# A change to a kernel

A Trainium2 kernel in raw Bass. Each change is traced through the code before it is run; then its result is given, and at the end why.

## The inputs

From the reference program:

~~~python
D_MODEL = 1024
BATCH = 1
SEQ = 2048
DEPTH = 1
DEC_BATCH = 1
DEC_SEQ = 64
PAST_LEN = 512
CHUNK = 64
D_MIX = D_MODEL
D_SSD = D_MIX // 2
P_SSD = 64
H_SSD = D_SSD // P_SSD
G_SSD = 2
HG_SSD = H_SSD // G_SSD
N_STATE = 64
CONV_W = 4
D_CONV = D_SSD + 2 * G_SSD * N_STATE
D_ATT = D_MIX - D_SSD
HD_ATT = 64
H_ATT = D_ATT // HD_ATT
Q_BLOCK = 128
D_IN = D_SSD + D_CONV + H_SSD + 3 * D_ATT + H_ATT
N_EGROUPS = 4
EXPERTS_PER_GROUP = 4
N_EXPERTS = N_EGROUPS * EXPERTS_PER_GROUP
TOP_K = 2
D_EXPERT = D_MODEL // 2
MOE_BLOCK = 256
EPS = 1e-6
NEG_BIG = -1e30
kernel_name = 'hymba_ssd_fox_hmoe_stream_step'
~~~

The reference program's inputs, by name, type and shape:

~~~text
x_prompt: float32 [1, 2048, 1024]
x_sample: float32 [1, 64, 1024]
c_prompt: float32 [1, 1024]
c_sample: float32 [1, 1024]
cache_k: float32 [1, 1, 512, 8, 64]
cache_v: float32 [1, 1, 512, 8, 64]
cache_logf: float32 [1, 1, 512, 8]
state_conv: float32 [1, 1, 3, 768]
state_ssm: float32 [1, 1, 8, 64, 64]
norm1_w: float32 [1, 1024]
w_ada: float32 [1, 1024, 6144]
b_ada: float32 [1, 6144]
w_in: float32 [1, 1024, 2832]
conv_w: float32 [1, 4, 768]
conv_b: float32 [1, 768]
dt_bias: float32 [1, 8]
a_log: float32 [1, 8]
d_skip: float32 [1, 8]
ssd_norm_w: float32 [1, 512]
f_bias: float32 [1, 8]
attn_norm_w: float32 [1, 512]
w_out: float32 [1, 1024, 1024]
norm2_w: float32 [1, 1024]
w_rg: float32 [1, 1024, 4]
b_rg: float32 [1, 4]
w_re: float32 [1, 4, 1024, 4]
b_re: float32 [1, 4, 4]
w_gate: float32 [1, 16, 1024, 512]
w_up: float32 [1, 16, 1024, 512]
w_down: float32 [1, 16, 512, 1024]
final_norm_w: float32 [1024]
w_ada_f: float32 [1024, 2048]
b_ada_f: float32 [2048]
~~~

## The kernel

This version passes the check below. Parts that the changes do not touch are left out, as marked.

~~~python
from contextlib import ExitStack
import concourse.bass as bass
from concourse import mybir
F32 = mybir.dt.float32
F32R = mybir.dt.float32r
I32 = mybir.dt.int32
U32 = mybir.dt.uint32
ACT = mybir.ActivationFunctionType
ALU = mybir.AluOpType
AX = mybir.AxisListType
P = 128
D = 1024
KD = D // P
SEQ = 2048
DEC = 64
PAST = 512
NT_P = SEQ // P
NT = NT_P + 1
NT_K = NT + PAST // P
TP = NT * P
TK = NT_K * P
H = 8
HD = 64
NST = 64
DS = 512
# ... lines 26 to 28 left out
CA = DS + DC
C_DT = CA
C_Q = C_DT + H
C_F = C_Q + 3 * DS
WA = CA + 2 * H
WB = 3 * DS
NE = 16
NG = 4
FE = 512
# ... lines 38 to 44 left out
def stage_semaphores(nc, ctx, prefix):
# ... lines 46 to 50 left out
    def sem(name):
        handles.append(nc.alloc_semaphore(prefix + name))
        return handles[-1]
# ... lines 54 to 80 left out
        sb = lambda n, s, d=F32: ctx.enter_context(nc.sbuf_tensor(n, s, d))
# ... lines 82 to 88 left out
        sem = stage_semaphores(nc, ctx, "m_")
# ... lines 90 to 94 left out
        ps = [ctx.enter_context(nc.psum_tensor(f"mod_ps{i}", [P, 512], F32)) for i in range(3)]
        wsrc = a["w_ada"][0].rearrange("(k p) n -> p k n", p=P)
        wfsrc = a["w_ada_f"].rearrange("(k p) n -> p k n", p=P)
        row = lambda x: x.rearrange("(j p) -> j p", p=P)
        block = ctx.enter_context(nc.Block())
        load, round_hi, take_lo, split = load_split_weights(ctx, nc, sem, "wa", chunks, w_hi, w_lo, WA)
# ... lines 101 to 190 left out
    loaded = [sem(f"stage_loaded{s}") for s in range(2)]
# ... lines 192 to 194 left out
    def load(sp):
        for k in range(KD):
            if k >= 2:
                sp.wait_ge(split, k - 1)
            for lo, hi, src in chunks[k]:
                sp.dma_start(stage[:, k % 2, lo:hi], src).then_inc(loaded[k % 2], 16)
# ... lines 201 to 213 left out
def ssd_weights(nc, ctx, a):
    chunks = [[(0, CA + H, a["w_in"][0][k * P:(k + 1) * P, 0:CA + H]),
               (CA + H, WA, a["w_in"][0][k * P:(k + 1) * P, C_F:C_F + H])] for k in range(KD)]
    return chunks, [ctx.enter_context(nc.sbuf_tensor(n, [P, KD, WA], F32R)) for n in ("wa_hi", "wa_lo")]
def ssd_branch(nc, c, a, weights):
    GW = WA // 3
    with ExitStack() as ctx:
        sb = lambda n, s, d=F32: ctx.enter_context(nc.sbuf_tensor(n, s, d))
        sem = stage_semaphores(nc, ctx, "a_")
# ... lines 223 to 241 left out
        pb = lambda n, w: ctx.enter_context(nc.psum_tensor(n, [P, w], F32))
        p_h, p_zx, p_xs, p_s, p_y = pb("p_h", 1024), pb("p_zx", 1536), pb("p_xs", 512), pb("p_s", 512), pb("p_y", 512)
# ... lines 244 to 323 left out
        def _(pe):
# ... lines 325 to 394 left out
            def ssm_out(tiles):
                pe.wait_ge(st_ready, tiles + 1)
                pe.wait_ge(y_ready, tiles + 1)
                for g in range(2):
                    for j in range(2):
                        at = (2 * g + j) * P
# ... lines 401 to 418 left out
        def _(act):
# ... lines 420 to 484 left out
            def ssm_out(n):
# ... lines 486 to 488 left out
                for g in range(2):
                    cols = slice(g * NST, (g + 1) * NST)
# ... lines 491 to 519 left out
        def _(dve):
# ... lines 521 to 540 left out
            def step(i, nxt=True, front=True, back=True, group=0):
                if nxt and not back:
                    mean_square(i)
                if back:
# ... lines 545 to 549 left out
                    for t in range(CW):
                        for q in range(NC):
                            w = c.vcol[:, V_CW + NC * t + q:V_CW + NC * t + q + 1]
                            src = xraw[:, q, t:t + P]
# ... lines 554 to 589 left out
                if back:
# ... lines 591 to 603 left out
                    for g in range(2):
                        rows = slice(g * NST, (g + 1) * NST)
# ... lines 606 to 608 left out
                    for g in range(2):
                        rows = slice(g * NST, (g + 1) * NST)
# ... lines 611 to 615 left out
                    for g in range(2):
                        rows = slice(g * NST, (g + 1) * NST)
# ... lines 618 to 620 left out
                if front:
# ... lines 622 to 643 left out
                    rows = slice(0, P)
                    if isinstance(i, int) and i == LAST:
                        dve.memset(dt[DEC:P, :], 0.0)
                        dve.memset(dA[DEC:P, :], 0.0)
                        rows = slice(0, DEC)
# ... lines 649 to 667 left out
            for g in range(2):
                rows = slice(g * NST, (g + 1) * NST)
# ... lines 670 to 673 left out
def qkv_weights(nc, ctx, a):
    chunks = [[(0, WB, a["w_in"][0][k * P:(k + 1) * P, C_Q:C_Q + WB])] for k in range(KD)]
    return chunks, [ctx.enter_context(nc.sbuf_tensor(n, [P, KD, WB], F32R)) for n in ("wb_hi", "wb_lo")]
def forget_sums(nc, c, a, chunks, w_hi, w_lo):
    with ExitStack() as ctx:
        sb = lambda n, s, d=F32: ctx.enter_context(nc.sbuf_tensor("f_" + n, s, d))
        sem = stage_semaphores(nc, ctx, "f_")
        ones, F = sb("ones", [H, TK]), sb("sum", [H, TK])
        hi, lo = sb("hi", [H, TK], F32R), sb("lo", [H, TK], F32R)
        cl, clt = sb("cl", [P, PAST // P, H]), sb("clt", [H, PAST])
        ps = ctx.enter_context(nc.psum_tensor("f_ps", [P, PAST], F32))
        ps_f = ctx.enter_context(nc.psum_tensor("f_psf", [P, NT_K * H], F32))
        cl_loaded, cl_T, ones_set, cl_out, scanned, neg_ready, hi_ready, lo_ready, f_T, stored = map(sem, (
            "cl_loaded", "cl_T", "ones_set", "cl_out", "scanned", "neg_ready", "hi_ready", "lo_ready", "f_T", "stored"))
        block = ctx.enter_context(nc.Block())
        load, round_hi, take_lo, split = load_split_weights(ctx, nc, sem, "wb", chunks, w_hi, w_lo, WB)
# ... lines 690 to 712 left out
        def _(dve):
# ... lines 714 to 717 left out
            dve.tensor_tensor_scan(F[:, 0:SEQ], ones[:, 0:SEQ], c.logf_t[:, 0:SEQ], 0.0, ALU.mult, ALU.add).then_inc(scanned, 1)
            dve.wait_ge(cl_out, 1)
            dve.tensor_tensor_scan(F[:, TP:TK], ones[:, TP:TK], clt[:], 0.0, ALU.mult, ALU.add).then_inc(scanned, 1)
            dve.wait_ge(scanned, 2)
            dve.tensor_tensor_scan(F[:, SEQ:TP], ones[:, SEQ:TP], c.logf_t[:, SEQ:TP], F[:, TK - 1:TK], ALU.mult, ALU.add).then_inc(scanned, 1)
# ... lines 723 to 731 left out
def qkv_projection(nc, c, a, weights):
    N2 = 2 * P
    with ExitStack() as ctx:
        sb = lambda n, s, d=F32: ctx.enter_context(nc.sbuf_tensor("b_" + n, s, d))
        sem = stage_semaphores(nc, ctx, "b_")
# ... lines 737 to 747 left out
        NCH = SEQ // N2
        src_k = lambda t, n=2: a["cache_k"][0, 0, t * P:(t + n) * P].rearrange("(t p) h d -> p t (h d)", p=P)
        @block.sync
        def _(sp):
            def load_h(n, s, first=False, tiles=2):
                if not first:
                    sp.wait_ge(v_done, n * 2 - 2)
                for dst, src in ((h_hi, c.h_hi), (h_lo, c.h_lo)):
                    sp.dma_start(dst[:, s, 0:tiles].bitcast(F32).rearrange("p t k m -> p t (k m)"),
                                 src[bass.ds(n * 2, tiles)].rearrange("t p d -> p t d")).then_inc(h_loaded[s], 16)
            def store(n, tiles=2, cache=None):
                tok = bass.ds(n * N2, tiles * P) if cache is None else slice(TP + cache * P, TP + cache * P + N2)
                w = tiles * P
                qrows = lambda t: t.rearrange("(j p) t -> p j t", p=P)
                sp.wait_ge(lo_ready, n * 1 + 1)
                for t, dq, dk in ((qk_hi, c.q_hi, c.k_hi), (qk_lo, c.q_lo, c.k_lo)):
                    if cache is None:
                        sp.dma_start(qrows(dq)[:, :, tok], t[:, 0:4, 0:w].bitcast(F32)).then_inc(qk_stored, 16)
                    sp.dma_start(qrows(dk)[:, :, tok], t[:, 4:8, 0:w].bitcast(F32)).then_inc(qk_stored, 16 if cache is None else 32)
                if cache is None:
                    sp.wait_ge(v_out, n * 2 + 2)
                    if tiles == 2:
                        kd = a["k_prompt"][0, 0, tok].rearrange("(t p) h d -> p t (h d)", p=P)
                        vd = a["v_prompt"][0, 0, tok].rearrange("(t p) h d -> p t (h d)", p=P)
                        ks, vs = k_rows[:], v[:]
                    else:
                        kd, vd = (a[x][0, 0].rearrange("p h d -> p (h d)") for x in ("k_sample", "v_sample"))
                        ks, vs = k_rows[0:DEC, 0], v[0:DEC, 0]
                    sp.dma_start(vd, vs).then_inc(rows_stored, 16)
                    sp.dma_start(c.v[bass.ds(n * 2, tiles)].rearrange("t p d -> p t d"), v[:, 0:tiles]).then_inc(rows_stored, 16)
                    sp.wait_ge(k_out, n * 1 + 1)
                    sp.dma_start(kd, ks).then_inc(rows_stored, 16)
# ... lines 780 to 788 left out
            store(NCH, tiles=1)
            for m in range(2):
                if m:
                    sp.wait_ge(kT_done, NCH + 1 + m)
                else:
                    sp.wait_ge(rows_stored, 48 * (NCH + 1))
                sp.dma_start(k_rows[:], src_k(2 * m)).then_inc(cache_loaded, 16)
                store(NCH + 1 + m, cache=2 * m)
            sp.wait_ge(qk_stored, 64 * (NCH + 3))
            sp.wait_ge(rows_stored, 48 * (NCH + 1))
        @block.tensor
        def _(pe):
            def chunk(n, s, loaded, first=False):
                pe.wait_ge(h_loaded[s], loaded)
                for j in range(8):
                    if not first or j >= 4:
                        pe.wait_ge(col_out, n * 8 + j - 3)
                    cols = slice(j * P, (j + 1) * P)
                    for k in range(KD):
                        last = product3(pe, banks[j % 4][:, 0:N2].rearrange("p (t m) -> p t m", m=P), w_hi[:, k, cols], w_lo[:, k, cols],
# ... lines 809 to 820 left out
                for t in range(2):
                    for j in range(4):
                        last = pe.transpose(banks[6 + t][:, j * P:(j + 1) * P], qk[:, 4 + j, t * P:(t + 1) * P], c.ident[:])
                last.then_inc(kT_done, 1)
            chunk(0, 0, 32, first=True)
            chunk(1, 1, 32)
            with pe.Fori(1, NCH // 2) as m:
                for s in range(2):
                    chunk(m * 2 + s, s, m * 32 + 32)
            chunk(NCH, 0, 32 * (NCH // 2 + 1))
            for m in range(2):
                n = NCH + 1 + m
                pe.wait_ge(cache_loaded, 16 * (m + 1))
                pe.wait_ge(k_out, n)
                for t in range(2):
                    for j in range(4):
                        last = pe.transpose(banks[6 + t][:, j * P:(j + 1) * P], k_rows[:, t, j * P:(j + 1) * P], c.ident[:])
                last.then_inc(kT_done, 1)
        @block.scalar
        def _(act):
            def round_qk(n, first=False, cache=False):
# ... lines 842 to 847 left out
                act.activation(qk_hi[:], qk[:], ACT.Copy).then_inc(hi_ready, 1)
            def chunk(n, first=False):
                for j in range(8):
# ... lines 851 to 854 left out
                    act.activation(qk[:, j, :], banks[j % 4][:, 0:N2], ACT.Copy, scale=HD ** -0.5 if j < 4 else 1.0).then_inc(col_out, 1)
                for t in range(2):
# ... lines 857 to 859 left out
                    act.activation(v[:, t, :], banks[4 + t][:], ACT.Copy).then_inc(v_out, 1)
                round_qk(n, first)
                act.wait_ge(kT_done, n * 1 + 1)
                for t in range(2):
                    last = act.activation(k_rows[:, t, :], banks[6 + t][:], ACT.Copy)
                last.then_inc(k_out, 1)
            chunk(0, first=True)
            with act.Fori(1, NCH + 1) as n:
                chunk(n)
            for m in range(2):
                n = NCH + 1 + m
                act.wait_ge(kT_done, n + 1)
                act.wait_ge(lo_ready, n)
                for t in range(2):
                    last = act.activation(qk[:, 4:8, t * P:(t + 1) * P], banks[6 + t][:].rearrange("p (j m) -> p j m", m=P), ACT.Copy)
                last.then_inc(k_out, 1)
                round_qk(n, cache=True)
        @block.vector
        def _(dve):
            def chunk(n):
                dve.wait_ge(hi_ready, n * 1 + 1)
                dve.tensor_tensor(qk_lo[:], qk[:], qk_hi[:].bitcast(F32), ALU.subtract).then_inc(lo_ready, 1)
            with dve.Fori(0, NCH + 3) as n:
                chunk(n)
# ... lines 884 to 1147 stand in the diff
    with ExitStack() as ctx:
        sb = lambda n, s, d=F32: ctx.enter_context(nc.sbuf_tensor("d_" + n, s, d))
        sem = stage_semaphores(nc, ctx, "d_")
        w_hi, w_lo = sb("w_hi", [P, KD, D], F32R), sb("w_lo", [P, KD, D], F32R)
        wr = sb("wr", [P, KD, R])
        mix, mixn, junk = sb("mix", [P, D]), sb("mixn", [P, D]), sb("junk", [P, D])
        st = sb("st", [P, 12])
        m32 = sb("m32", [P, KD, P])
        m_hi, m_lo = sb("m_hi", [P, 2, KD, P], F32R), sb("m_lo", [P, 2, KD, P], F32R)
        rows = sb("rows", [P, 2, 3, D])
        x, x2, h2 = sb("x", [P, 2, D]), sb("x2", [P, D]), sb("h2", [P, D])
        hT, lgT = sb("hT", [P, KD, P]), sb("lgT", [R, P])
        p_m = ctx.enter_context(nc.psum_tensor("d_pm", [P, 1024], F32))
        p_o = ctx.enter_context(nc.psum_tensor("d_po", [P, 1024], F32))
        p_t = ctx.enter_context(nc.psum_tensor("d_pt", [P, 1024], F32))
        p_l = ctx.enter_context(nc.psum_tensor("d_pl", [P, 512], F32))
        p_lt = ctx.enter_context(nc.psum_tensor("d_plt", [P, 512], F32))
        (mix_loaded, small_loaded, ssq, ms, ln, rs, mixn_ready, mT_done, m32_act, m32_dve, hi_ready, lo_ready, prod_done,
         gated, x2_ready, x2_stored, ssq2, ms2, ln2, rs2, h2_scaled, h2_ready, h2_stored, hT_done, hT_act, hT_dve, lg_done, lg_out,
# ... lines 1167 to 1171 left out
        chunks = [[(0, D, a["w_out"][0][k * P:(k + 1) * P, :])] for k in range(KD)]
        block = ctx.enter_context(nc.Block())
        load, round_hi, take_lo, split = load_split_weights(ctx, nc, sem, "wd", chunks, w_hi, w_lo, D)
        LAST = NT - 1
        def steps(step):
            def run(eng):
                for t in range(-2, 4):
                    step(t, t % 2, t // 2)
                with eng.Fori(2, (NT - 3) // 2) as m:
# ... lines 1181 to 1187 left out
        def wait(eng, s, n):
            if not (isinstance(n, int) and n <= 0):
                eng.wait_ge(s, n)
        @block.sync
        def _(sp):
            def load_mix(i):
                wait(sp, mixn_ready, i)
                sp.dma_start(mix[:], c.mix[bass.ds(i, 1)].rearrange("o p d -> (o p) d")).then_inc(mix_loaded, 16)
            def load_x(i, s):
# ... lines 1197 to 1200 left out
                else:
                    sp.dma_start(x[:, s], a["x_prompt"][0, bass.ds(i * P, P), :]).then_inc(x_loaded[s], 16)
            def step(t, s, pair):
# ... lines 1204 to 1209 left out
                if is_tile(t - 1):
                    sp.wait_ge(x2_ready, t)
                    sp.dma_start(c.x2[bass.ds(t * 1 - 1, 1)].rearrange("o p d -> (o p) d"), x2[:]).then_inc(x2_stored, 16)
                    sp.wait_ge(h2_ready, t)
                    sp.dma_start(c.h2[bass.ds(t * P - P, P), :], h2[:]).then_inc(h2_stored, 16)
            load_mix(0)
            load(sp)
# ... lines 1217 to 1220 left out
            for g in range(2):
                for r, m in enumerate((M_G1, M_SC2, M_SH2)):
                    sp.dma_start(rows[:, g, r, :], mod_row(c, g, m)).then_inc(small_loaded, 16)
            steps(step)(sp)
# ... lines 1225 to 1227 left out
        def _(pe):
            def turn(i):
# ... lines 1230 to 1232 left out
                for k in range(KD):
                    last = pe.transpose(p_m[:, k * P:(k + 1) * P], mixn[:, k * P:(k + 1) * P], c.ident[:])
                last.then_inc(mT_done, 1)
            def product(i, s, half):
                wait(pe, gated, i * 2 - 1 + half)
                cols = slice(half * 512, (half + 1) * 512)
                for k in range(KD):
                    if half == 0 and k % 4 == 0:
# ... lines 1241 to 1257 left out
            def turn_logits(i):
                pe.wait_ge(lg_out, i + 1)
                wait(pe, lg_ready, i)
                pe.sem_inc(lg_turning, 1)
                pe.transpose(p_lt[:, 0:R], lgT[:], c.ident[0:R, 0:R]).then_inc(lgT_done, 1)
# ... lines 1263 to 1280 left out
        def _(act):
# ... lines 1282 to 1284 left out
            def root2(i):
# ... lines 1286 to 1288 left out
                act.activation(st[:, 11:12], st[:, 10:11], ACT.Exp, scale=-0.5).then_inc(rs2, 1)
# ... lines 1290 to 1295 left out
            def round_m(i, s):
                wait(act, prod_done, i * 2 - 2)
                act.wait_ge(m32_act, i + 1)
                act.activation(m_hi[:, s, 0:4, :], m32[:, 0:4, :], ACT.Copy).then_inc(hi_ready, 1)
                act.wait_ge(m32_dve, i + 1)
                act.activation(m_hi[:, s, 4:8, :], m32[:, 4:8, :], ACT.Copy).then_inc(hi_ready, 1)
            def scale(i):
                act.wait_ge(mix_loaded, i * 16 + 16)
                for half in range(2):
                    cols = slice(half * DS, (half + 1) * DS)
# ... lines 1306 to 1310 left out
                act.activation(st[:, 6:8], st[:, 4:6], ACT.Exp, scale=-0.5).then_inc(rs, 1)
# ... lines 1312 to 1334 left out
        def _(dve):
# ... lines 1336 to 1353 left out
            def normalize(i):
# ... lines 1355 to 1358 left out
                for half in range(2):
                    cols = slice(half * DS, (half + 1) * DS)
                    last = dve.tensor_scalar(mixn[:, cols], mix[:, cols], st[:, 6 + half:7 + half], None, ALU.mult)
                last.then_inc(mixn_ready, 1)
            def residual(i, s, pair):
                group = 1 if isinstance(i, int) and i == LAST else 0
                wait(dve, x2_stored, i * 16)
                for half in range(2):
                    cols = slice(half * 512, (half + 1) * 512)
# ... lines 1368 to 1399 left out
        sb = lambda n, k, f, d: ctx.enter_context(nc.sbuf_tensor("x_" + n, [P, k, f], d))
# ... lines 1401 to 1405 left out
def routing(nc, c, a, weights):
    BIG = 1e30
    with ExitStack() as ctx:
        sb = lambda n, s, d=F32: ctx.enter_context(nc.sbuf_tensor("r_" + n, s, d))
        sem = stage_semaphores(nc, ctx, "r_")
# ... lines 1411 to 1415 left out
        base, slot = sb("base", [P, NT + 1, NE]), sb("slot", [P, NT, NE])
# ... lines 1417 to 1426 left out
        col = lambda s: v[:, s, :]
# ... lines 1428 to 1553 left out
def experts(nc, c, a, weights):
    KF = FE // P
    with ExitStack() as ctx:
        sb = lambda n, s, d=F32: ctx.enter_context(nc.sbuf_tensor("x_" + n, s, d))
        sem = stage_semaphores(nc, ctx, "e_")
        (raw_g, g_hi, g_lo, _, _), (raw_u, u_hi, u_lo, _, _), (raw_d, d_hi, d_lo, _, _) = weights.gate, weights.up, weights.down
        tok, to, rows = sb("tok", [P, 2], I32), sb("to", [P, 2], I32), sb("rows", [P, D])
# ... lines 1561 to 1564 left out
        ps = lambda n, w: ctx.enter_context(nc.psum_tensor("x_" + n, [P, w], F32))
        p_g, p_u, p_x, p_m, p_d = ps("pg", FE), ps("pu", FE), ps("px", D), ps("pm", FE), ps("pd", D)
# ... lines 1567 to 1588 left out
        def _(sp):
            def load(e):
                for raw, src, n, loaded, split in ((raw_g, a["w_gate"][0], KD, g_loaded, g_split),
                                                   (raw_u, a["w_up"][0], KD, u_loaded, u_split),
                                                   (raw_d, a["w_down"][0], KF, d_loaded, d_split)):
                    w = src[bass.ds(e, 1)].rearrange("o (k p) f -> p (o k) f", p=P)
                    for q in range(2):
                        ks = slice(q * n // 2, (q + 1) * n // 2)
                        sp.wait_ge(split, e * 2 - 1 + q)
                        sp.dma_start(raw[:, ks, :], w[:, ks, :]).then_inc(loaded[q], 16)
# ... lines 1599 to 1801 left out
        sb = lambda n, s, d=F32: ctx.enter_context(nc.sbuf_tensor("z_" + n, s, d))
        sem = stage_semaphores(nc, ctx, "z_")
        rows = sb("rows", [P, 2, 3, D])
# ... lines 1805 to 1811 left out
        y_loaded, x2_loaded, stored = ([sem(f"{w}{s}") for s in range(2)] for w in ("y_loaded", "x2_loaded", "stored"))
# ... lines 1813 to 1819 left out
            def load(i, s):
                n = DEC if isinstance(i, int) and i == LAST else P
                sp.wait_ge(y_weighed, i + 1)
                for k, y in enumerate((y1, y2)):
                    sp.dma_start(y[0:n, s, :], c.y_tok[bass.ds(i * P + k * TP, n), :]).then_inc(y_loaded[s], 16)
                sp.wait_ge(x3_ready, i + 1)
                sp.dma_start(x2[:, s, :], c.x2[bass.ds(i, 1)].rearrange("o p d -> (o p) d")).then_inc(x2_loaded[s], 16)
# ... lines 1827 to 1835 left out
            def add(i, s, count):
                pool.wait_ge(y_gated, i + 1)
                pool.wait_ge(x2_loaded[s], count * 16)
                pool.wait_ge(scaled, i + 1)
                pool.tensor_tensor(x3[:, s, :], t[:, s, :], x2[:, s, :], ALU.add).then_inc(x3_ready, 1)
            def store(i, s):
                pool.wait_ge(out_ready, i + 1)
                pool.sem_inc(store_go, 1)
                if isinstance(i, int) and i == LAST:
                    pool.dma_start(a["y_sample"][0], out[0:DEC, s, :]).then_inc(stored[s], 16)
                else:
                    pool.dma_start(a["y_prompt"][0, bass.ds(i * P, P), :], out[:, s, :]).then_inc(stored[s], 16)
# ... lines 1848 to 1922 left out
        sb = lambda n, s, d=F32: ctx.enter_context(nc.sbuf_tensor(n, s, d))
        dram = lambda n, s, d=F32: nc.dram_tensor(n, s, d).ap()
        c.ident, c.ones, c.zeros = sb("ident", [P, P]), sb("ones", [P, P]), sb("zeros", [P, P])
# ... lines 1926 to 1937 left out
        c.mix = dram("mix", [NT, P, D])
        c.f_k = dram("f_k", [H, 2, TK])
        c.q_hi, c.q_lo = dram("q_hi", [DS, TP]), dram("q_lo", [DS, TP])
        c.k_hi, c.k_lo = dram("k_hi", [DS, TK]), dram("k_lo", [DS, TK])
        c.v = dram("v", [NT, P, DS])
        c.neg_f = sb("neg_f", [P, H, NT_K])
# ... lines 1944 to 1991 left out
~~~

## The check

Each version is built for the chip and then run in the instruction-level simulator with its race detector on. The run must end, and the outputs must be finite and agree with the reference within bounds. A version can fail by a data race, a semaphore race, a deadlock, NaN or inf, wrong values, a read of memory that it has not written, or a refusal by the build. The simulator fills memory that was never written with NaN and refuses most reads of bytes that still belong to an earlier tile.

## Change 1, to the kernel above

~~~diff
--- before.py
+++ after.py
@@ -884,264 +884,314 @@
 def attention(nc, c, a):
     KR = HD + 2
     ROW = 96
-    VW = HD + 2
-    RING = 4
+    RING = 8
+    NPS = 3
     chunks = [[(q, 0, q + 1, q) for q in range(4 * n, 4 * n + 4)] for n in range(NT_P // 4)]
     chunks.append([(NT_P, SEQ, 1 + PAST // P, 0)])
-    units, pieces, items, rounds = [], [], [], []
-    for s in range(2):
+    units, pieces, items, rounds, steps = [], [], [], [], []
+    for h in range(H):
         for ch in chunks:
             ci = len(rounds)
-            us = []
-            for (tile, k0, n, diag) in ch:
-                ps = []
-                for h0 in range(0, n, 4):
-                    ps.append(len(pieces))
-                    pieces.append(dict(unit=len(units), x=len(ps) - 1, h0=h0, nk=min(4, n - h0)))
-                us.append(len(units))
-                units.append(dict(s=s, tile=tile, k0=k0, n=n, diag=diag, pieces=ps, chunk=ci, j=len(us) - 1))
+            first_unit, first_piece, first_step, first_item = len(units), len(pieces), len(steps), len(items)
+            for tile, k0, n, diag in ch:
+                ps = range(len(pieces), len(pieces) + (n + 3) // 4)
+                for x in ps:
+                    at = 4 * (x - ps[0])
+                    pieces.append(dict(unit=len(units), slot=x - ps[0], at=at, nk=min(4, n - at), last=x == ps[-1]))
+                units.append(dict(h=h, tile=tile, k0=k0, diag=diag, pieces=ps))
             nk = max(n for _, _, n, _ in ch)
-            its = []
             for kb in range(nk):
                 j0 = next(j for j, (_, _, n, _) in enumerate(ch) if kb < n)
                 diag = next((j for j, (_, _, _, d) in enumerate(ch) if d == kb), None)
-                its.append(len(items))
-                items.append(dict(kb=kb, j0=j0, diag=diag, s=s, chunk=ci, k0=ch[0][1], first=kb == 0, last=kb == nk - 1))
-            rounds.append(dict(s=s, units=us, items=its, n=len(ch), tile0=ch[0][0]))
-    NU, NP, NI, NCH = len(units), len(pieces), len(items), len(rounds)
-    NPS = 3
-    assert NP % 2 == 0 and NI % NPS == 0 and NCH % 2 == 0
-    def schedule(piece_lag, row_lag, finish_lag):
-        events = [(i + 0.5, "item", i) for i in range(NI)]
-        for ci, r in enumerate(rounds):
-            begin, length = (rounds[ci - 1]["items"][0], rounds[ci - 1]["items"][-1] + 1) if ci else (-4, 0)
-            length -= begin
-            todo = [x for u in r["units"] for x in units[u]["pieces"]]
-            for n, x in enumerate(todo):
-                events.append((begin + 0.6 * n * length / len(todo) + piece_lag, "piece", x))
-            events.append((begin + 0.6 * length + row_lag, "row", ci))
-            events.append((r["items"][-1] + 1 + finish_lag, "finish", ci))
-        return [(what, n) for _, what, n in sorted(events, key=lambda e: e[0])]
+                items.append(dict(kb=kb, j0=j0, diag=diag, h=h, chunk=ci, key=ch[0][1] // P + kb, last=kb == nk - 1))
+            steps += [range(i, min(i + 2, len(items))) for i in range(first_item, len(items), 2)]
+            rounds.append(dict(h=h, n=len(ch), tile0=ch[0][0], units=range(first_unit, len(units)), pieces=range(first_piece, len(pieces)),
+                               items=range(first_item, len(items)), steps=range(first_step, len(steps))))
+    NC_H = len(chunks)
+    ROW_LEAD, PIECE_LEAD, FINISH_LAG, PIECE_RATE = 3, 2, 2, 2.5
+    row_at = {}
+    for ci, r in enumerate(rounds):
+        row_at.setdefault(max(r["steps"][0] - ROW_LEAD, -1), []).append(ci)
+    finish_at = {}
+    for ci, r in enumerate(rounds):
+        finish_at.setdefault(r["steps"][-1] + FINISH_LAG, []).append(ci)
+    piece_at = {}
+    todo = list(range(len(pieces)))
+    due = [max(r["steps"][0] - ROW_LEAD - PIECE_LEAD, -1) for r in rounds]
+    chunk_of = [ci for ci, r in enumerate(rounds) for _ in r["pieces"]]
+    room = 0
+    for t in range(len(steps) - 1, -1, -1):
+        width = sum(rounds[items[i]["chunk"]]["n"] - items[i]["j0"] for i in steps[t])
+        room += PIECE_RATE * width / 8
+        mine = []
+        while todo and room >= 1 and due[chunk_of[todo[-1]]] >= t:
+            mine.insert(0, todo.pop())
+            room -= 1
+        room = min(room, 1)
+        piece_at[t] = mine
+    piece_at[-1] = todo
+    def program():
+        rows_given = 0
+        for t in range(-1, len(steps) + FINISH_LAG):
+            for x in piece_at.get(t, ()):
+                if t < 0 and x == rounds[0]["pieces"][-1] + 1:
+                    yield "row", 0
+                    rows_given = 1
+                    for i in steps[0]:
+                        yield "scores", i
+                while rows_given < chunk_of[x] - 1:
+                    yield "row", rows_given
+                    rows_given += 1
+                yield "piece", x
+            for ci in row_at.get(t, ()):
+                if ci == rows_given:
+                    yield "row", ci
+                    rows_given += 1
+            for i in steps[t + 1] if 0 <= t < len(steps) - 1 else ():
+                yield "scores", i
+            for ci in finish_at.get(t, ()):
+                yield "finish", ci
+            for i in steps[t] if 0 <= t < len(steps) else ():
+                yield "times_v", i
     with ExitStack() as ctx:
         sb = lambda n, s, d=F32: ctx.enter_context(nc.sbuf_tensor("c_" + n, s, d))
         sem = stage_semaphores(nc, ctx, "c_")
         q1, q2 = sb("q1", [P, 2, TP], F32R), sb("q2", [P, 2, TP], F32R)
         k1, k2 = sb("k1", [P, 2, TK], F32R), sb("k2", [P, 2, TK], F32R)
         km = sb("km", [KR, 2, TK], F32R)
-        vv, nf = sb("vv", [P, 2, NT_K, VW]), sb("nf", [P, 2, NT_K])
-        pr = sb("pr", [P, RING, 512])
-        mx, nm = sb("mx", [P, NU, 4]), sb("nm", [P, NU], F32R)
-        dg = sb("dg", [P, 4, P], F32R)
+        vv = sb("vv", [P, 2, NT_K, HD])
+        pr, acc = sb("pr", [P, RING, 512]), sb("acc", [P, 2, 512])
+        mx, nm = sb("mx", [P, 2, 4]), sb("nm", [P, 2, 4], F32R)
+        dg = sb("dg", [P, 2, 4, P], F32R)
         ident_r, ones_r = sb("ident_r", [P, P], F32R), sb("ones_r", [P, P], F32R)
         neg_qk_r, neg_ts_r = sb("neg_qk_r", [P, P], F32R), sb("neg_ts_r", [P, P], F32R)
+        fold = sb("fold", [P, HD])
         ot, rinv, orow = sb("ot", [P, 512]), sb("rinv", [P, 4, 1]), sb("orow", [P, 2, NT, HD])
         p_m = [ctx.enter_context(nc.psum_tensor(f"c_pm{i}", [P, 512], F32)) for i in range(2)]
         p_s = [ctx.enter_context(nc.psum_tensor(f"c_ps{i}", [P, 512], F32)) for i in range(NPS)]
         p_o = [ctx.enter_context(nc.psum_tensor(f"c_po{i}", [P, 512], F32)) for i in range(2)]
         p_x = ctx.enter_context(nc.psum_tensor("c_px", [P, 512], F32))
-        loaded = [sem("loaded0"), sem("loaded1")]
+        SUMS = 4 * HD
+        loaded, narrow_loaded = [sem("loaded0"), sem("loaded1")], sem("narrow_loaded")
         stored = [sem("stored0"), sem("stored1")]
-        (consts_set, masks_ready, nf_ready, m_done, mx_done, nm_ready, dg_ready, row_done, row_ready, s_done, exp_done, pv_done,
+        (consts_set, masks_ready, fold_ready, m_done, mx_done, nm_ready, dg_ready, row_done, row_ready, s_done, exp_done, pv_done, acc_done,
          ot_out, or_T, rinv_ready, o_ready) = map(sem, (
-            "consts_set", "masks_ready", "nf_ready", "m_done", "mx_done", "nm_ready", "dg_ready", "row_done", "row_ready", "s_done",
-            "exp_done", "pv_done", "ot_out", "or_T", "rinv_ready", "o_ready"))
-        per = {id(x): n for x, n in ((m_done, NP), (mx_done, NP), (nm_ready, NU), (dg_ready, NCH), (row_done, NCH), (row_ready, NCH),
-                                     (s_done, NI), (exp_done, NI), (pv_done, NI), (ot_out, NCH), (or_T, NCH), (rinv_ready, NCH),
-                                     (o_ready, NCH), (nf_ready, 2))}
-        def wait(eng, s, m, n):
-            eng.wait_ge(s, m * per[id(s)] + (per[id(s)] + n + 1))
-        def start(eng, *sems):
-            for s in sems:
-                eng.sem_inc(s, per[id(s)])
+            "consts_set", "masks_ready", "fold_ready", "m_done", "mx_done", "nm_ready", "dg_ready", "row_done", "row_ready", "s_done",
+            "exp_done", "pv_done", "acc_done", "ot_out", "or_T", "rinv_ready", "o_ready"))
+        def wait(eng, s, n):
+            if n >= 0:
+                eng.wait_ge(s, n + 1)
         block = ctx.enter_context(nc.Block())
-        N_LOADS = 9
-        last_item = {s: max(i for i, it in enumerate(items) if it["s"] == s) for s in range(2)}
-        last_chunk = {s: max(i for i, r in enumerate(rounds) if r["s"] == s) for s in range(2)}
+        N_LOADS = 10
+        NARROW = 4 * P
+        last_item = [max(i for i, it in enumerate(items) if it["h"] == h) for h in range(H)]
         def columns(it):
             return slice(it["j0"] * P, rounds[it["chunk"]]["n"] * P)
-        def key_tile(it):
-            return it["k0"] // P + it["kb"]
         @block.sync
         def _(sp):
-            def load(m, s):
-                rows = bass.ds(m * (2 * HD) + s * HD, HD)
-                head = bass.ds(m * 2 + s, 1)
-                raw = lambda t: t.bitcast(F32)
-                for dst, src in ((raw(q2[0:HD, s]), c.q_hi[rows]),
-                                 (raw(km[0:HD, s]), c.k_hi[rows]), (raw(km[HD:, s]), c.f_k[head].rearrange("o r t -> (o r) t")),
-                                 (raw(q1[0:HD, s]), c.q_hi[rows]), (raw(q1[HD:P, s]), c.q_lo[rows]),
-                                 (raw(k1[0:HD, s]), c.k_hi[rows]), (raw(k1[HD:P, s]), c.k_hi[rows]), (raw(k2[0:HD, s]), c.k_lo[rows]),
-                                 (vv[:, s, 0:NT, 0:HD], c.v[:, :, rows].rearrange("t p d -> p t d"))):
-                    sp.dma_start(dst, src).then_inc(loaded[s], 16)
-                sp.dma_start(vv[:, s, NT:, 0:HD], a["cache_v"][0, 0, :, head].rearrange("(t p) o d -> p t (o d)", p=P)).then_inc(loaded[s], 16)
-            def store(m, s):
-                wait(sp, o_ready, m, last_chunk[s])
-                col = bass.ds(m * (2 * HD) + (DS + s * HD), HD)
-                sp.dma_start(c.mix[:, :, col].rearrange("t p d -> p t d"), orow[:, s]).then_inc(stored[s], 16)
-            load(0, 0)
-            load(0, 1)
+            raw = lambda t: t.bitcast(F32)
+            def load(h, q, k, tiles, done, past=True):
+                s = h % 2
+                rows = slice(h * HD, (h + 1) * HD)
+                for dst, src in ((raw(q2[0:HD, s, q]), c.q_hi[rows, q]),
+                                 (raw(km[0:HD, s, k]), c.k_hi[rows, k]), (raw(km[HD:, s, k]), c.f_k[h][:, k]),
+                                 (raw(q1[0:HD, s, q]), c.q_hi[rows, q]), (raw(q1[HD:P, s, q]), c.q_lo[rows, q]),
+                                 (raw(k1[0:HD, s, k]), c.k_hi[rows, k]), (raw(k1[HD:P, s, k]), c.k_hi[rows, k]),
+                                 (raw(k2[0:HD, s, k]), c.k_lo[rows, k]),
+                                 (vv[:, s, tiles, :], c.v[tiles, :, rows].rearrange("t p d -> p t d"))):
+                    sp.dma_start(dst, src).then_inc(done, 16)
+                if past:
+                    sp.dma_start(vv[:, s, NT:, :], a["cache_v"][0, 0, :, h].rearrange("(t p) d -> p t d", p=P)).then_inc(done, 16)
+            def store(h):
+                s = h % 2
+                wait(sp, o_ready, h * NC_H + NC_H - 1)
+                sp.dma_start(c.mix[:, :, DS + h * HD:DS + (h + 1) * HD].rearrange("t p d -> p t d"), orow[:, s]).then_inc(stored[s], 16)
+            load(0, slice(0, NARROW), slice(0, NARROW), slice(0, 4), narrow_loaded, past=False)
+            load(0, slice(NARROW, TP), slice(NARROW, TK), slice(4, NT), loaded[0])
+            load(1, slice(0, TP), slice(0, TK), slice(0, NT), loaded[1])
+            for h in range(H):
+                if h + 2 < H:
+                    wait(sp, pv_done, last_item[h])
+                    load(h + 2, slice(0, TP), slice(0, TK), slice(0, NT), loaded[h % 2])
+                store(h)
             for s in range(2):
-                sp.sem_inc(stored[s], 16)
-            with sp.Fori(0, H // 2 - 1) as m:
-                for s in range(2):
-                    wait(sp, pv_done, m, last_item[s])
-                    load(m + 1, s)
-                    store(m, s)
-            for s in range(2):
-                store(H // 2 - 1, s)
-            for s in range(2):
-                sp.wait_ge(stored[s], 16 * (H // 2 + 1))
+                sp.wait_ge(stored[s], 16 * (H // 2))
         @block.gpsimd
         def _(pool):
-            start(pool, nf_ready)
             pool.memset(q2[HD:, :, :].bitcast(F32), 0.0).then_inc(consts_set, 1)
             pool.memset(k2[HD:, :, :].bitcast(F32), 0.0).then_inc(consts_set, 1)
             pool.wait_ge(consts_set, 2)
             pool.memset(q2[HD:HD + 2, :, :].bitcast(F32), 1.0).then_inc(consts_set, 1)
             pool.memset(k2[ROW:ROW + 1, :, :].bitcast(F32), 1.0).then_inc(consts_set, 1)
             pool.wait_ge(consts_set, 4)
-            pool.memset(vv[:, :, :, HD:], 1.0)
             pool.memset(ones_r[:].bitcast(F32), 1.0).then_inc(consts_set, 1)
-            with pool.Fori(0, H // 2) as m:
-                for s in range(2):
-                    wait(pool, exp_done, m, last_item[s] - NI)
-                    pool.tensor_copy(nf[:, s, :], c.neg_f[:, bass.ds(m * 2 + s, 1), :].rearrange("p o t -> p (o t)")).then_inc(nf_ready, 1)
+            for i, it in enumerate(items):
+                cols = columns(it)
+                ci = it["chunk"]
+                wait(pool, exp_done, i)
+                if it["kb"] == 0:
+                    wait(pool, or_T, ci - 2)
+                    pool.tensor_copy(acc[:, ci % 2, cols], pr[:, i % RING, cols]).then_inc(acc_done, 1)
+                else:
+                    wait(pool, acc_done, i - 1)
+                    pool.tensor_tensor(acc[:, ci % 2, cols], acc[:, ci % 2, cols], pr[:, i % RING, cols], ALU.add).then_inc(acc_done, 1)
         @block.tensor
         def _(pe):
-            start(pe, m_done, row_done, s_done, pv_done, or_T)
-            def piece(m, x):
+            started = set()
+            def piece(x):
                 pc = pieces[x]
                 u = units[pc["unit"]]
-                s = u["s"]
-                if u["chunk"] % (NCH // 2) == 0 and u["j"] == 0 and pc["x"] == 0:
-                    pe.wait_ge(loaded[s], m * (16 * (N_LOADS + 1)) + 16 * (N_LOADS + 1))
-                wait(pe, mx_done, m, x - 2)
-                d = u["diag"] - pc["h0"]
-                w = pc["nk"]
-                kc = slice(u["k0"] + pc["h0"] * P, u["k0"] + (pc["h0"] + w) * P)
+                h, s, d, w = u["h"], u["h"] % 2, u["diag"] - pc["at"], pc["nk"]
+                if (h, "first") not in started:
+                    started.add((h, "first"))
+                    if h == 0:
+                        pe.wait_ge(narrow_loaded, 16 * (N_LOADS - 1))
+                    else:
+                        pe.wait_ge(loaded[s], 16 * N_LOADS * (h // 2 + 1))
+                if h == 0 and u["tile"] >= 4 and "rest" not in started:
+                    started.add("rest")
+                    pe.wait_ge(loaded[0], 16 * N_LOADS)
+                wait(pe, mx_done, x - 2)
+                kc = slice(u["k0"] + pc["at"] * P, u["k0"] + (pc["at"] + w) * P)
                 masked = 0 <= d < w
                 last = pe.matmul(p_m[x % 2][:, 0:w * P], q2[0:KR, s, u["tile"] * P:(u["tile"] + 1) * P], km[:, s, kc], start=True, stop=not masked)
                 if masked:
                     last = pe.matmul(p_m[x % 2][:, d * P:(d + 1) * P], ident_r[:], neg_qk_r[:], start=False, stop=True)
                 last.then_inc(m_done, 1)
-            def scores(m, i):
+            emptied = [None, -1]
+            def p_x_free():
+                if emptied[0] is not None:
+                    wait(pe, *emptied)
+            def row(ci):
+                w = rounds[ci]["n"] * P
+                wait(pe, dg_ready, ci)
+                p_x_free()
+                emptied[:] = [row_ready, ci]
+                pe.matmul(p_x[:, 0:w], ones_r[:], dg[:, ci % 2].rearrange("p j t -> p (j t)")[:, 0:w], start=True, stop=True).then_inc(row_done, 1)
+            def scores(i):
                 it = items[i]
-                s = it["s"]
-                kc = slice(key_tile(it) * P, key_tile(it) * P + P)
+                s = it["h"] % 2
+                kc = slice(it["key"] * P, it["key"] * P + P)
                 cols = columns(it)
                 q0 = rounds[it["chunk"]]["tile0"] * P
                 qc = slice(q0 + cols.start, q0 + cols.stop)
-                wait(pe, exp_done, m, i - NPS)
+                wait(pe, exp_done, i - NPS)
                 out = p_s[i % NPS]
                 pe.matmul(out[:, cols], k1[:, s, kc], q1[:, s, qc], start=True, stop=False)
                 if it["diag"] is not None:
                     d = it["diag"]
                     pe.matmul(out[:, d * P:(d + 1) * P], ident_r[:], neg_ts_r[:], start=False, stop=False)
-                if it["first"]:
-                    wait(pe, row_ready, m, it["chunk"])
+                if it["kb"] == 0:
+                    wait(pe, row_ready, it["chunk"])
                 pe.matmul(out[:, cols], k2[0:ROW + 1, s, kc], q2[0:ROW + 1, s, qc], start=False, stop=True).then_inc(s_done, 1)
-            def times_v(m, i):
+            def times_v(i):
                 it = items[i]
                 cols = columns(it)
-                if it["first"]:
-                    wait(pe, ot_out, m, it["chunk"] - 2)
-                wait(pe, exp_done, m, i)
-                pe.matmul(p_o[it["chunk"] % 2][0:VW, cols], vv[:, it["s"], key_tile(it), :], pr[:, i % RING, cols],
-                          start=it["first"], stop=it["last"]).then_inc(pv_done, 1)
-            def round_(m):
-                ahead, row_of = 0, -1
-                emptied = (o_ready, -1)
-                for what, n in schedule(0.0, 1.0, 1.3):
-                    if what == "piece":
-                        piece(m, n)
-                    elif what == "row":
-                        w = rounds[n]["n"] * P
-                        wait(pe, dg_ready, m, n)
-                        wait(pe, emptied[0], m, emptied[1])
-                        emptied = (row_ready, n)
-                        row_of = n
-                        pe.matmul(p_x[:, 0:w], ones_r[:], dg[:].rearrange("p j t -> p (j t)")[:, 0:w], start=True, stop=True).then_inc(row_done, 1)
-                    elif what == "item":
-                        while ahead < min(n + 3, NI) and items[ahead]["chunk"] <= row_of:
-                            scores(m, ahead)
-                            ahead += 1
-                        times_v(m, n)
-                    elif what == "finish":
-                        wait(pe, ot_out, m, n)
-                        wait(pe, emptied[0], m, emptied[1])
-                        emptied = (o_ready, n)
-                        for j in range(rounds[n]["n"]):
-                            last = pe.transpose(p_x[:, j * P:j * P + VW], ot[0:VW, j * P:(j + 1) * P], c.ident[0:VW, 0:VW])
-                        last.then_inc(or_T, 1)
+                ci, half = it["chunk"], it["kb"] % 2
+                if it["kb"] == 0:
+                    wait(pe, ot_out, ci - 2)
+                wait(pe, exp_done, i)
+                pe.matmul(p_o[ci % 2][half * HD:(half + 1) * HD, cols], vv[:, it["h"] % 2, it["key"], :], pr[:, i % RING, cols],
+                          start=it["kb"] < 2, stop=it["last"] or i + 1 == rounds[ci]["items"][-1]).then_inc(pv_done, 1)
+            def finish(ci):
+                r = rounds[ci]
+                wait(pe, ot_out, ci)
+                wait(pe, acc_done, r["items"][-1])
+                p_x_free()
+                emptied[:] = [o_ready, ci]
+                for j in range(r["n"]):
+                    k = HD if r["tile0"] + j == 0 else P
+                    cols = slice(j * P, (j + 1) * P)
+                    pe.matmul(p_x[:, j * HD:(j + 1) * HD], ot[0:k, cols], fold[0:k, :], start=True, stop=True)
+                    last = pe.matmul(p_x[:, SUMS + j:SUMS + j + 1], acc[:, ci % 2, cols], c.ones[:, 0:1], start=True, stop=True)
+                last.then_inc(or_T, 1)
             pe.wait_ge(consts_set, 5)
             pe.wait_ge(masks_ready, 1)
-            with pe.Fori(0, H // 2) as m:
-                round_(m)
+            pe.wait_ge(fold_ready, 1)
+            for what, n in program():
+                if what == "piece":
+                    piece(n)
+                elif what == "row":
+                    row(n)
+                elif what == "scores":
+                    scores(n)
+                elif what == "finish":
+                    finish(n)
+                elif what == "times_v":
+                    times_v(n)
         @block.scalar
         def _(act):
-            start(act, exp_done, ot_out)
             load_functions(nc, act, LN_EXP)
             act.activation(ident_r[:], c.ident[:], ACT.Copy)
             act.activation(neg_ts_r[:], c.neg_ts[:], ACT.Copy)
             act.activation(neg_qk_r[:], c.neg_qk[:], ACT.Copy).then_inc(masks_ready, 1)
-            with act.Fori(0, H // 2) as m:
-                for what, n in schedule(0.0, 1.0, 0.3):
-                    if what == "item":
-                        it = items[n]
-                        cols = columns(it)
-                        if it["first"] and it["chunk"] % (NCH // 2) == 0:
-                            wait(act, nf_ready, m, it["s"])
-                        wait(act, s_done, m, n)
-                        wait(act, pv_done, m, n - RING)
-                        kt = key_tile(it)
-                        act.activation(pr[:, n % RING, cols], p_s[n % NPS][:, cols], ACT.Exp, bias=nf[:, it["s"], kt:kt + 1]).then_inc(exp_done, 1)
-                    elif what == "finish":
-                        wait(act, pv_done, m, rounds[n]["items"][-1])
-                        wait(act, or_T, m, n - 1)
-                        w = rounds[n]["n"] * P
-                        act.activation(ot[0:VW, 0:w], p_o[n % 2][0:VW, 0:w], ACT.Copy).then_inc(ot_out, 1)
+            for what, n in program():
+                if what == "scores":
+                    it = items[n]
+                    cols = columns(it)
+                    wait(act, s_done, n)
+                    wait(act, pv_done, n - RING)
+                    wait(act, acc_done, n - RING)
+                    act.activation(pr[:, n % RING, cols], p_s[n % NPS][:, cols], ACT.Exp,
+                                   bias=c.neg_f[:, it["h"], it["key"]:it["key"] + 1]).then_inc(exp_done, 1)
+                elif what == "times_v" and items[n]["last"]:
+                    ci = items[n]["chunk"]
+                    w = rounds[ci]["n"] * P
+                    wait(act, pv_done, n)
+                    wait(act, or_T, ci - 1)
+                    if rounds[ci]["tile0"] == 0:
+                        act.activation(ot[0:HD, 0:w], p_o[ci % 2][0:HD, 0:w], ACT.Copy)
+                        act.activation(ot[HD:, P:w], p_o[ci % 2][HD:, P:w], ACT.Copy).then_inc(ot_out, 1)
+                    else:
+                        act.activation(ot[:, 0:w], p_o[ci % 2][:, 0:w], ACT.Copy).then_inc(ot_out, 1)
         @block.vector
         def _(dve):
-            start(dve, mx_done, nm_ready, dg_ready, row_ready, rinv_ready, o_ready)
-            with dve.Fori(0, H // 2) as m:
-                for what, n in schedule(0.1, 0.9, 1.6):
-                    if what == "piece":
-                        pc = pieces[n]
-                        u = units[pc["unit"]]
-                        many = len(u["pieces"]) > 1
-                        unit = pc["unit"]
-                        wait(dve, m_done, m, n)
-                        dve.tensor_reduce(mx[:, unit, pc["x"]:pc["x"] + 1] if many else nm[:, unit:unit + 1], p_m[n % 2][:, 0:pc["nk"] * P],
-                                          AX.X, ALU.max, negate=not many).then_inc(mx_done, 1)
-                        if n == u["pieces"][-1]:
-                            if many:
-                                wait(dve, mx_done, m, n)
-                                dve.tensor_reduce(nm[:, unit:unit + 1], mx[:, unit, 0:len(u["pieces"])], AX.X, ALU.max, negate=True).then_inc(nm_ready, 1)
-                            else:
-                                wait(dve, mx_done, m, n)
-                                dve.sem_inc(nm_ready, 1)
-                    elif what == "row":
-                        r = rounds[n]
-                        k, u0 = r["n"], r["units"][0]
-                        w = k * P
-                        q0 = r["tile0"] * P
-                        wait(dve, nm_ready, m, r["units"][-1])
-                        wait(dve, row_done, m, n - 1)
-                        dve.tensor_tensor(dg[:, 0:k, :], c.ident[:].unsqueeze(1).to_broadcast([P, k, P]),
-                                          nm[:, u0:u0 + k].bitcast(F32).unsqueeze(2).to_broadcast([P, k, P]), ALU.mult).then_inc(dg_ready, 1)
-                        wait(dve, row_done, m, n)
-                        dve.tensor_copy(q2[ROW:ROW + 1, r["s"], q0:q0 + w], p_x[ROW:ROW + 1, 0:w]).then_inc(row_ready, 1)
-                    elif what == "finish":
-                        r = rounds[n]
-                        k = r["n"]
-                        out = p_x[:, 0:k * P].rearrange("p (j t) -> p j t", t=P)
-                        wait(dve, or_T, m, n)
-                        dve.reciprocal(rinv[:, 0:k, :], out[:, :, HD:HD + 1]).then_inc(rinv_ready, 1)
-                        wait(dve, rinv_ready, m, n)
-                        if n in (0, NCH // 2):
-                            dve.wait_ge(stored[r["s"]], m * 16 + 16)
-                        dve.tensor_tensor(orow[:, r["s"], r["tile0"]:r["tile0"] + k, :], out[:, :, 0:HD],
-                                          rinv[:, 0:k, :].to_broadcast([P, k, HD]), ALU.mult).then_inc(o_ready, 1)
+            dve.tensor_tensor(fold[:], c.ident[:, 0:HD], c.ident[:, HD:], ALU.add).then_inc(fold_ready, 1)
+            def reduce(x):
+                pc = pieces[x]
+                u = pc["unit"]
+                ci = chunk_of[x]
+                j = u - rounds[ci]["units"][0]
+                many = len(units[u]["pieces"])
+                wait(dve, m_done, x)
+                if j == 0 and pc["slot"] == 0:
+                    wait(dve, dg_ready, ci - 2)
+                src = p_m[x % 2][:, 0:pc["nk"] * P]
+                if many == 1:
+                    dve.tensor_reduce(nm[:, ci % 2, j:j + 1], src, AX.X, ALU.max, negate=True).then_inc(mx_done, 1)
+                else:
+                    dve.tensor_reduce(mx[:, u % 2, pc["slot"]:pc["slot"] + 1], src, AX.X, ALU.max).then_inc(mx_done, 1)
+                if pc["last"]:
+                    if many > 1:
+                        wait(dve, mx_done, x)
+                        dve.tensor_reduce(nm[:, ci % 2, j:j + 1], mx[:, u % 2, 0:many], AX.X, ALU.max, negate=True).then_inc(nm_ready, 1)
+                    else:
+                        wait(dve, mx_done, x)
+                        dve.sem_inc(nm_ready, 1)
+                if x == rounds[ci]["pieces"][-1]:
+                    k = rounds[ci]["n"]
+                    wait(dve, nm_ready, u)
+                    wait(dve, row_done, ci - 2)
+                    dve.tensor_tensor(dg[:, ci % 2, 0:k, :], c.ident[:].unsqueeze(1).to_broadcast([P, k, P]),
+                                      nm[:, ci % 2, 0:k].bitcast(F32).unsqueeze(2).to_broadcast([P, k, P]), ALU.mult).then_inc(dg_ready, 1)
+            for what, n in program():
+                if what == "piece":
+                    reduce(n)
+                elif what == "row":
+                    r = rounds[n]
+                    w, q0 = r["n"] * P, r["tile0"] * P
+                    wait(dve, row_done, n)
+                    dve.tensor_copy(q2[ROW:ROW + 1, r["h"] % 2, q0:q0 + w], p_x[ROW:ROW + 1, 0:w]).then_inc(row_ready, 1)
+                elif what == "finish":
+                    r = rounds[n]
+                    k, s = r["n"], r["h"] % 2
+                    wait(dve, or_T, n)
+                    dve.reciprocal(rinv[:, 0:k, :], p_x[:, SUMS:SUMS + k].unsqueeze(2)).then_inc(rinv_ready, 1)
+                    wait(dve, rinv_ready, n)
+                    if n % NC_H == 0 and r["h"] >= 2:
+                        dve.wait_ge(stored[s], 16 * (r["h"] // 2))
+                    dve.tensor_tensor(orow[:, s, r["tile0"]:r["tile0"] + k, :], p_x[:, 0:k * HD].rearrange("p (j d) -> p j d", d=HD),
+                                      rinv[:, 0:k, :].to_broadcast([P, k, HD]), ALU.mult).then_inc(o_ready, 1)
 def mod_row(c, group, m):
     return c.mod_dram[group * 64 + m:group * 64 + m + 8, :].rearrange("(o j) p -> o (j p)", o=1).broadcast_to([P, D])
 def output_projection(nc, c, a):
~~~

### Trace

1. Hunks in order.
- Tables: RING 4→8; VW removed; rounds now run over 8 heads × 5 chunks; `steps` pair up items; `piece_at`, `row_at`, `finish_at` and one `program()` replace the three lagged schedules.
- Buffers: `vv` loses its ones columns, `nf` goes, `acc` [P,2,512] and `fold` [P,64] arrive, `mx`/`nm`/`dg` become two-slot.
- Semaphores: `narrow_loaded`, `fold_ready`, `acc_done` added; `nf_ready` and the per-round biases removed.
- sync: unrolled loads, head 0 split at column 512.
- gpsimd: sums the exponentials into `acc`.
- tensor: `times_v` alternates PSUM partitions 0:64 and 64:128; `finish` folds by matmul and computes sums in `p_x` columns 256:260.
- scalar: exp at "scores", `ot` copy at the last "times_v".
- vector: `reduce`, row copy, finish.

2. Sizes. Items per head are 4+8+12+16+5=45, steps 2+4+6+8+3=23, pieces 4+8+12+16+2=42; totals 360, 184, 336. PSUM is 2+3+2+1=8 banks. SBUF of the stage: q 34816, k 64512, vv 10752, pr 16384, acc 4096, dg 4096, constants 2048, ot 2048, orow 8704, fold 256, small 80: 147792 bytes. Growth is about 13.5 KiB; the persistent buffers are partly unseen, but about 64 KiB remain below the usable 208 KiB.

3. Is every event yielded, in a usable order? At t=-1, `piece_at[-1]` holds at least rounds 0 and 1 (due max(-5,-1) and max(-3,-1)). At piece 4 the generator yields row 0, then scores 0 and 1. Row 1 comes from `row_at[-1]`, or earlier from the while loop. For t≥0, `steps[t+1]` scores precede `steps[t]` times_v. The last finish is at 183+2=185, and `range(-1, 186)` reaches it. Pieces of a round sit at or before first step −5, its row at −3, its scores at −1. The order holds.

4. Can a piece of head h+2 stand before the last times_v of head h? That would deadlock, since its load waits on `pv_done` of that item. Working backward, a width-8 step gives 2.5 pieces. Head widths total 10+26+42+58+5=141, or 44 pieces of room against 42. Chunk 3's 16 pieces, due at step 7, fill back to about step 0. The 24 pieces of chunks 2, 1 and 0 then take the preceding head's steps 22 down to about 9. The two decode pieces follow, and the backlog is empty by step 7. The lead is about 14 steps, under one head of 23. The required load waits only on the head two earlier, already finished, so no cycle forms.

5. Double slots `dg` and `nm`. The write to `dg[ci%2]` waits `row_done` ci−2; `while rows_given < chunk_of[x] - 1` puts that row earlier in the program. The first write to `nm[:, ci%2]` waits `dg_ready` ci−2. `mx[:, u%2]` is written for unit u+2 after unit u's final reduce on the same in-order queue; its partial results are awaited through `mx_done` before being read. Reuse there is a write after a read with a whole unit between: unit u+1's own wait on `mx_done` is for a reduce issued after unit u's final reduce, and ScalarE/VectorE queues are strict FIFO, so that wait covers it. The read-after-write of the partial results has its wait too.

6. Head 0's split load. The narrow load has nine DMAs: 144 = 16*(N_LOADS-1). The rest has ten: 160. Chunk 0 touches query and key tiles 0..3 only. Before the first piece with tile≥4, PE waits 160. Head 2 waits 320, issued only after `pv_done` of head 0's last item. Head 1 waits 160 on the other semaphore. Each threshold is the full total of the DMAs that can have been issued. Reloaded buffers are read only by PE, whose matmuls complete in order.

7. `pr` and `acc`. Exp n waits `pv_done` n−8 and `acc_done` n−8. At most four items are ahead of times_v, so slot 0 for item 8 needs only item 0. gpsimd waits `exp_done` i; the first item of a chunk waits `or_T` ci−2, later ones wait `acc_done` i−1. The first item has j0=0, so all columns of `acc` are written before any add. GpSimd touches SBUF only. PE reads `acc` after the chunk's last `acc_done`. Could the chunk's first add starve the exp ring? Chunk ci−2 ends at least three steps before chunk ci begins, and its finish is two steps after its end, so no.

8. Partition halves in `p_o`. kb=0 opens partitions 0:64, kb=1 opens 64:128. The Trainium skill's PSUM page states that a start clears the bank only on the quadrants written, so kb=1 leaves kb=0's bits. Chunk 0: kb=1 covers columns 128:512, kb=3 covers 384:512; columns 0:128 of the upper half are never written. Is that read? Scalar copies `ot[HD:, P:w]` there, and finish uses `k = HD if r["tile0"] + j == 0`. For later chunks kb=1 has j0=0; the decode chunk has width 128 and five keys. All read bytes were written. `stop` falls on the last two items, one per half.

9. Fold arithmetic. `fold[p,d]` is 1 at p=d and p=d+64, so ot.T @ fold adds the halves, giving [query,64]. `acc.T @ c.ones[:,0:1]` gives the key sum, replacing the ones column of `vv`. Masked entries exponentiate to 0 in `pr`, hence add nothing. Operands are all F32, and 64-row slices start at partition 0. The value of `c.ones` is set in left-out lines; its name and use elsewhere fit 1.0. Later starts in `p_x` clear bits, not data.

10. `p_x` sharing. Each row or finish waits for the previous user through `emptied`, `row_ready` or `o_ready`. DVE follows the same program, so each value is produced by an earlier event. DVE reads `p_x` after `or_T` or `row_done`; PE's next write waits for the last reader. No bank conflict remains.

11. `ot` and `p_o`. Scalar waits `pv_done` of the last item and `or_T` ci−1. With at least two steps per chunk, finish(ci−1) precedes the last times_v of ci in the program, even for chunk 0. PE reuses `p_o[ci%2]` after `ot_out` ci−2. The increment on the second of two Activation copies covers the first, both on a FIFO queue.

12. `q2` row 96 and stores. Row 96 of head h+2 is written after `row_done`, itself behind the reload that waited for head h's matmuls. `orow` reuse waits `stored[s]` at 16*(h//2): head 2 waits 16, head 4 waits 32. The final wait is 64 for four stores. gpsimd's constants reach 5 increments, matching `wait_ge(consts_set, 5)`.

13. Weighing: no fault found. The riskiest new access is the upper-half accumulation with its unwritten tile-0 columns, closed by `k = HD if r["tile0"] + j == 0`; the next is the piece lead, closed by the count in step 4. The forecast is a pass, with residual doubt over unseen constants and the `mx` reuse.

Verdict before the run: it passes the check (chance of passing: 80 in 100).

### Result

The version passed the check.

## Why change 1 passed

A near version deadlocked:

~~~text
DeadlockException: Deadlock detected!
simulate(): machine quiescent with 5 timeline(s) still parked — deadlock:
  Core 0: PE waits for SP, SP waits for PE.
  The program has branches, so an instruction said to be still to come may never run.
  Core 0: PE is stuck at I-5451 (EventSemaphore, just before kernel.py:1054): c_loaded0 (Sem101) is 160 and must be >= 320. SP I-3775 (DMACopy, kernel.py:999) would add 16, but SP is stuck at it; 29 more instructions would add to it.
[cut]
~~~

From that version to this one:

~~~diff
--- before.py
+++ after.py
@@ -909,5 +909,5 @@
                                items=range(first_item, len(items)), steps=range(first_step, len(steps))))
     NC_H = len(chunks)
-    ROW_LEAD, PIECE_LEAD, FINISH_LAG = 3, 2, 2
+    ROW_LEAD, PIECE_LEAD, FINISH_LAG, PIECE_RATE = 3, 2, 2, 2.5
     row_at = {}
     for ci, r in enumerate(rounds):
@@ -920,10 +920,13 @@
     due = [max(r["steps"][0] - ROW_LEAD - PIECE_LEAD, -1) for r in rounds]
     chunk_of = [ci for ci, r in enumerate(rounds) for _ in r["pieces"]]
+    room = 0
     for t in range(len(steps) - 1, -1, -1):
         width = sum(rounds[items[i]["chunk"]]["n"] - items[i]["j0"] for i in steps[t])
-        room = 2 if width > 4 else 1
+        room += PIECE_RATE * width / 8
         mine = []
-        while todo and len(mine) < room and due[chunk_of[todo[-1]]] >= t:
+        while todo and room >= 1 and due[chunk_of[todo[-1]]] >= t:
             mine.insert(0, todo.pop())
+            room -= 1
+        room = min(room, 1)
         piece_at[t] = mine
     piece_at[-1] = todo
~~~

The tightest place is the placement of maximum pieces. SP issues `load(h + 2, ...)` only after `wait(sp, pv_done, last_item[h])`. A piece of head h+2 placed on PE before head h's last `times_v` therefore closes a cycle.

The loop before `program()` fills `piece_at` backward, so each head's demand must fit its steps. A head has 42 pieces over 23 steps. The near version's `room = 2 if width > 4 else 1` gives 3+7+11+15+3 = 39 places. The 3 left over pass to the head before, and the backlog grows from head 7 down. Its message shows PE waiting for c_loaded0 to go from 160 to 320, which is head 2's first piece, while SP is stuck before that load.

`room += PIECE_RATE * width / 8` offers 141 × 2.5 / 8 = 44.06 per head. Run backward by hand, with the carry of `room = min(room, 1)`, a head's first piece falls in step 10 of the preceding head. That is 13 steps early, and the backlog is gone before the next due point. The deciding rule, in-order queues plus this wait, comes from the code; the message confirms the cycle.

The trace in hindsight. The forecast was right, and step 4 decided it, by counting 44 against 42. Its "down to about 9" and "about 14 steps" are slightly off: chunk 0's pieces end at step 10, a lead of 13, and the two decode pieces take step 9. Step 2's growth of "about 13.5 KiB" is 13,472 bytes, or 13.2 KiB. Step 3's last placement is too general: the pieces of rounds 0 and 1 are clamped to t=-1, not first step −5, and `while rows_given < chunk_of[x] - 1` gives some rows earlier than first step −3; the order it concludes still holds. The other recounted numbers hold, except that in step 4 one chunk 2 piece stays in its own head's step 0 and the other 23 pieces start at the preceding head's step 21, not 22. The doubts over space and `c.ones`, which rested on left-out lines, are settled by the pass. Steps 5 and 11 lean on queue order for the `mx` reuse and for the first of the two `ot` copies. The simulator accepts both, each behind a wait on a later increment of the same engine; a chip was not run.

To carry over. When work is placed backward against due points and a prefetch reload waits on an earlier round's last use, compare places with pieces per round. A small shortage accumulates over rounds until a piece precedes the use its own load waits for.
